# A change to a kernel

A Trainium2 kernel in raw Bass. Each change is traced through the code before it is run; then its result is given, and at the end why.

## The inputs

From the reference program:

~~~python
D_MODEL = 2048
BATCH = 1
SEQ = 512
DEPTH = 1
N_MEM = 256
MEM_HEADS = 4
MEM_HEAD_DIM = 128
MEM_WIDTH = MEM_HEADS * MEM_HEAD_DIM
MLA_HEADS = 8
QK_NOPE = 128
QK_ROPE = 64
V_HEAD = 128
Q_LORA = 512
KV_LORA = 512
ROPE_THETA = 10000.0
MAX_POS_OFFSET = 4096
Q_BLOCK = 128
MLA_WIDTH = MLA_HEADS * V_HEAD
LRU_WIDTH = 1024
LRU_BLOCKS = 8
LRU_BLOCK_DIM = LRU_WIDTH // LRU_BLOCKS
CONV_WIDTH = 4
CONV_PAD_LEFT = 2
LRU_C = 8.0
MIX_WIDTH = MLA_WIDTH + LRU_WIDTH
SPLIT_CQ = Q_LORA
SPLIT_CKV = SPLIT_CQ + KV_LORA
SPLIT_KPE = SPLIT_CKV + QK_ROPE
SPLIT_LRUX = SPLIT_KPE + LRU_WIDTH
IN_WIDTH = SPLIT_LRUX + LRU_WIDTH
PEER_HEADS = 8
N_KEYS = 128
N_EXPERTS = N_KEYS * N_KEYS
PEER_QUERY = 256
PEER_HALF = PEER_QUERY // 2
PEER_TOPK = 16
TOKEN_BLOCK = 128
DN_ALPHA = (2.0 * DEPTH) ** 0.25
DN_BETA = (8.0 * DEPTH) ** -0.25
LN_EPS = 1e-5
RMS_EPS = 1e-6
kernel_name = "hybrid_mla_rglru_peer_encoder"
~~~

The reference program's inputs, by name, type and shape:

~~~text
x: float32 [1, 512, 2048]
mem: float32 [1, 256, 2048]
positions: int32 [1, 512]
in_ln_g: float32 [2048]
in_ln_b: float32 [2048]
w_in: float32 [1, 2048, 3136]
q_norm_g: float32 [1, 512]
w_uq: float32 [1, 512, 1536]
kv_norm_g: float32 [1, 512]
w_ukv: float32 [1, 512, 2048]
conv_w: float32 [1, 4, 1024]
conv_b: float32 [1, 1024]
lru_wa: float32 [1, 2, 8, 128, 128]
lru_ba: float32 [1, 2, 1024]
lru_wx: float32 [1, 2, 8, 128, 128]
lru_bx: float32 [1, 2, 1024]
lru_lambda: float32 [1, 2, 1024]
attn_out_g: float32 [1, 1024]
lru_out_g: float32 [1, 1024]
w_out: float32 [1, 2048, 2048]
ln1_g: float32 [1, 2048]
ln1_b: float32 [1, 2048]
w_mq: float32 [1, 2048, 512]
w_mk: float32 [1, 2048, 512]
w_mv: float32 [1, 2048, 512]
w_mo: float32 [1, 512, 2048]
ln2_g: float32 [1, 2048]
ln2_b: float32 [1, 2048]
w_pq: float32 [1, 2048, 2048]
sub_keys1: float32 [1, 128, 128]
sub_keys2: float32 [1, 128, 128]
peer_u: float32 [1, 16384, 2048]
peer_v: float32 [1, 16384, 2048]
ln3_g: float32 [1, 2048]
ln3_b: float32 [1, 2048]
~~~

## The kernel

This version passes the check below. Parts that the changes do not touch are left out, as marked.

~~~python
import math
from contextlib import ExitStack
import numpy as np
import concourse.bass as bass
from concourse import mybir
F32 = mybir.dt.float32
I32 = mybir.dt.int32
U32 = mybir.dt.uint32
ALU = mybir.AluOpType
ACT = mybir.ActivationFunctionType
AX = mybir.AxisListType.X
P = 128
D = 2048
S = 512
NB = S // P
KT = D // P
MEM = 256
MH = 4
HEADS = 8
NOPE = 128
ROPE = 64
LORA = 512
LW = 1024
NL = LW // P
PH = 8
NK = 128
TOPK = 16
HK = PH * TOPK
HALVES = 2 * PH
CQ, CKV, KPE, LRUX = 512, 1024, 1088, 2112
ALPHA = 2.0 ** 0.25
LN_EPS = 1e-5
RMS_EPS = 1e-6
ATT_SCALE = (NOPE + ROPE) ** -0.5
MEM_SCALE = 128.0 ** -0.5
TW = 1024
NW = 8
BANK = 512
ARENA = 53 * 1000
C_CONVW, C_CONVB, C_BA, C_BX, C_LAM, C_QG, C_KVG, C_AG, C_LG, C_FREQ, C_SIGN = 0, 32, 40, 56, 72, 88, 92, 96, 104, 112, 113
NCOL = 114
TWO_PI_A = 6.28125
TWO_PI_B = float(np.float32(round((2 * math.pi - TWO_PI_A) * 2 ** 20) / 2 ** 20))
TWO_PI_C = float(2 * math.pi - TWO_PI_A - TWO_PI_B)
ROUND = 12582912.0
QUAD = [0, 1, 2, 3]
PE_ORDER = ([f"x1T{q}" for q in QUAD] + ["q", "qT", "sc", "pT", "pv"] + [f"wo{c}" for c in QUAD]
            + [f"x2T{q}" for q in QUAD]
            + ["pq0", "pq1", "pqT0", "pq2", "key0", "pqT1", "pq3", "key1", "pqT2", "key2", "pqT3", "key3"])
TILES_AT = {"q": 8, "wo0": 10, "wo1": 12, "wo2": 14, "wo3": 16, "pq0": 24, "pq1": 32, "pq2": 40, "pq3": 48}
PE_STEPS = [n for n in PE_ORDER if n not in TILES_AT]
ACT_STEPS = (["xs"] + [f"x1T{q}" for q in QUAD] + ["q", "qT", "exp", "pT", "pv"] + [f"x2T{q}" for q in QUAD]
             + ["keep", "pq0", "pq1", "pqT0", "pq2", "key0", "pqT1", "pq3", "key1", "pqT2", "key2", "pqT3", "key3"])
DVE_STEPS = ["max", "prob"] + [f"wo{c}" for c in QUAD] + ["x2"]
PE_AT = {n: k + 1 for k, n in enumerate(PE_STEPS)}
ACT_AT = {n: k + 1 for k, n in enumerate(ACT_STEPS)}
DVE_AT = {n: k + 1 for k, n in enumerate(DVE_STEPS)}
DB = 2
DT = DB * P
ET = 4
GROUPS = P // ET
JG = (NB - DB) * HK // 4
JB = HK // 4
TG = 32
JE, JM, JD = 4, 4, 6
J0 = JE * (NB - 1) + JM
STEPS = [[0, 1], [2], [3, 4], [5]]
assert J0 + JD * GROUPS // 4 == JG
HC = PH // 4
CH = HC * TOPK
class InOrder:
    def __init__(self, eng, sem):
        self.eng, self.sem, self.base, self.k, self.outer = eng, sem, 0, 0, []
    def __call__(self, ins, tick=None):
        ins.then_inc(self.sem, 1)
        self.k += 1
        self.eng.wait_ge(self.sem, self.base + self.k)
        if tick is not None:
            self.eng.sem_inc(tick, 1)
    def enter(self, i, per):
        self.outer.append((self.base + self.k, per))
        self.base, self.k = self.base + self.k + i * per, 0
    def leave(self, count):
        start, per = self.outer.pop()
        assert self.k == per, (self.k, per)
        self.base, self.k = start + count * per, 0
def build(nc, x, memT, pos, cols_d, w_once, w_block, wq_pairs, lru_w, keysT, gains, peer_u, peer_v, peer_ut,
          gates_d, out):
    N_ONCE = w_once.shape[0]
    N_BLOCK = w_block.shape[0]
    DENSE0 = N_ONCE + NB * N_BLOCK
    with ExitStack() as ctx:
        def sem(name):
            return ctx.enter_context(nc.semaphore(name))
        base = nc.sbuf_base
        arena = ctx.enter_context(nc.sbuf_tensor("arena", [P, ARENA], F32))
        at0 = [0]
        at_of = {}
        def place(name, cols, at=None, dt=F32):
            at = at0[0] if at is None else at
            at0[0] = at + cols
            at_of[name] = at
            assert at + cols <= ARENA
            v = arena[:, at:at + cols]
            return v if dt == F32 else v.bitcast(dt)
        X = place("X", NB * D, 0)
        A = place("A", KT * S, 8192)
        KN, V = A[:, 0:4096], A[:, 4096:8192]
        U_RING = A
        Y = place("Y", KT * S, 16384)
        MEMT = Y[:, 0:KT * MEM]
        V_RING = Y
        W = place("W", NW * TW, 24576)
        KM = place("KM", MH * MEM, 32768)
        VM = place("VM", 2 * 512, 33792)
        WD = [place(f"wd{e}", ET * DT, 32768 + e * ET * DT) for e in range(2)]
        C = place("C", 8 * S, 34816)
        GAIN_G, GAIN_B = C[:, 0:D], C[:, D:2 * D]
        at0[0] = 38912
        COLS = place("cols", NCOL)
        IDENT = place("ident", P)
        ONES = place("ones", P)
        KEYS = place("keys", 2 * NK)
        IOTA = place("iota", NK)
        C4 = place("c4", 16)
        SM = place("small", 256)
        IU = [place(f"iu{e}", 4, dt=I32) for e in range(2)]
        IV = [place(f"iv{e}", 4, dt=I32) for e in range(2)]
        DOT = [place(f"dot{e}", 4) for e in range(2)]
        GEL = [place(f"gel{e}", 4) for e in range(2)]
        AV = [place(f"act{e}", 4) for e in range(2)]
        SC = at0[0]
        COS, SINS, KR = (place(n, S) for n in ("cos", "sins", "kr"))
        RS = place("rs", S)
        SQ = [place(f"sq{e}", S) for e in range(2)]
        TMP, TMP2 = place("tmp", S), place("tmp2", S)
        SC2 = at0[0]
        LX = [place(f"lx{e}", S + 4) for e in range(2)]
        XC1 = [place(f"xc{e}", S) for e in range(2)]
        LWT = [place(f"lw{e}", 4 * P) for e in range(2)]
        R_ = [place(f"r{d}", S) for d in range(2)]
        I_ = [place(f"i{d}", S) for d in range(2)]
        D_ = [place(f"d{d}", S) for d in range(2)]
        H_ = [place(f"h{d}", S) for d in range(2)]
        at0[0] = SC2
        WQ = place("wq", 2048)
        QN = [place(f"qn{e}", S) for e in range(2)]
        QR = place("qr", S)
        PM = [place(f"pm{e}", S) for e in range(2)]
        PT = place("pt", 4 * S)
        VH = [place(f"vh{e}", 4 * P) for e in range(2)]
        at0[0] = SC
        XC = place("xc", D)
        XT = place("xT", D)
        PR, PRT = place("pr", 1024), place("prT", 1024)
        QB = [PR[:, e * 512:(e + 1) * 512] for e in range(2)]
        QT, OT = PRT[:, 0:512], PRT[:, 512:1024]
        SK = [place(f"key scores{e}", 512) for e in range(2)]
        CAND = place("cand", CH * TOPK)
        EQ = CAND
        TV = place("top values", 2 * CH)
        TI = place("top index", 2 * CH, dt=U32)
        TIF = place("top index as float", 2 * CH)
        CP = place("chosen places", CH, dt=U32)
        CA = place("first part", CH, dt=U32)
        CB = place("second part", CH, dt=U32)
        CAF, CBF = place("caf", CH), place("cbf", CH)
        S1, S2 = place("s1", CH), place("s2", CH)
        CV, GATE = place("chosen sums", HK), place("gate", HK)
        IDX4 = place("idx", NB * HK, dt=I32)
        GATE4 = place("gates", NB * HK)
        S14, S24 = place("first keys", NB * HK), place("second keys", NB * HK)
        ACC = place("acc", D)
        XT2 = place("xT dense", DB * D, SC)
        TB = arena[:, at_of["first keys"]:at_of["first keys"] + 3 * DT]
        WS = [place("ws0", NK * TG, 34816), place("ws1", NK * TG, at_of["pr"])]
        assert at0[0] <= at_of["idx"]
        OH = [place(f"one-hot{e}", 4 * 2 * NK, 32768 + e * 1024) for e in range(2)]
        at0[0] = at_of["pr"]
        G = [place(f"g{e}", ET * DT) for e in range(2)]
        GL = place("gelu", ET * DT)
        STATS, MV, RSTD, NEWTON = SM[:, 0:24], SM[:, 24:26], SM[:, 26:27], SM[:, 27:28]
        MX, NMX, RSUM, RINV = SM[:, 32:36], SM[:, 36:40], SM[:, 40:44], SM[:, 44:48]
        LM = [SM[:, 64 + 16 * k:80 + 16 * k] for k in range(6)]
        GS, GR = SM[:, 48:56], SM[:, 56:64]
# ... lines 186 to 189 left out
        ps = ctx.enter_context(nc.psum_tensor("ps", [P, 8, BANK], F32))
        def bank(k, n=BANK):
            return ps[:, k, 0:n]
        def col(k):
            return COLS[:, k:k + 1]
# ... lines 195 to 201 left out
        gain0_in, gain1_in, gain2_in, gain3_in = (sem(f"gain{k}_in") for k in range(4))
# ... lines 203 to 220 left out
        t_mm, pt_ev, pv_mm, o_ev, vh_done = sem("t_mm"), sem("pt_ev"), sem("pv_mm"), sem("o_ev"), sem("vh_done")
        o_added = sem("o_added")
        ln1_done = sem("ln1_done")
# ... lines 224 to 239 left out
        def _(sp):
# ... lines 241 to 245 left out
            for b in range(NB):
                sp.dma_start(X[:, b * D:(b + 1) * D], x[b * P:(b + 1) * P, :]).then_inc(x_in[b], 16)
                if b == 0:
                    sp.dma_start(GAIN_G, gains[0:1, :].partition_broadcast(P)).then_inc(gain0_in, 16)
                    sp.dma_start(GAIN_B, gains[1:2, :].partition_broadcast(P)).then_inc(gain0_in, 16)
            sp.dma_start(KEYS, keysT).then_inc(keys_in, 16)
            sp.dma_start(TMP.bitcast(I32), pos.partition_broadcast(P)).then_inc(pos_in, 16)
            with sp.Fori(1, N_ONCE // NW) as i:
                for s in range(NW):
# ... lines 255 to 270 left out
            def ring(k, before, src, split=False):
                s = (DENSE0 + k) % NW
                dst = W[:, s * TW:(s + 1) * TW]
                if split:
                    dst = dst.rearrange("p (t n) -> p t n", t=2)
                sp.wait_ge(w_used, before + (k - NW + 1))
                sp.dma_start(dst, src).then_inc(w_full[s], 16)
            def load_u(g, before):
                for k in range(NW):
                    ring(k, before, peer_ut[bass.ds(g * NW + k, 1), :, :].rearrange("t p n -> p (t n)"))
            def load_v(g, before):
                for k in range(NW):
                    c, m = k // 2, k % 2
                    ring(k, before, v_tiles[bass.ds(g * ET + 2 * m, 2), :, c * 512:(c + 1) * 512
                                            ].rearrange("t p n -> p t n"), True)
            def load_gates(g, par):
                sp.dma_start(WD[par].rearrange("p (g n) -> p g n", g=DT // TG),
                             gates_d[:, :, bass.ds(g * (ET * TG), ET * TG)].rearrange("g p n -> p g n")
                             ).then_inc(wd_in[par], 16)
# ... lines 290 to 301 left out
            load_gates(1, 1)
            sp.dma_start(GAIN_G, gains[6:7, :].partition_broadcast(P)).then_inc(gain3_in, 16)
            sp.dma_start(GAIN_B, gains[7:8, :].partition_broadcast(P)).then_inc(gain3_in, 16)
            with sp.Fori(1, GROUPS // 2) as i:
                for par in range(2):
                    g = i * 2 + par
# ... lines 308 to 317 left out
        def _(pool):
# ... lines 319 to 334 left out
            def copy_v(hp):
                for e in range(2):
                    pool.wait_ge(pv_mm, hp * 2 + (e + 1))
                    pool.sem_inc(pool_tick, 1)
                    pool.tensor_copy(VH[e].rearrange("p (t v) -> p t v", t=4),
                                     V.rearrange("p (t w) -> p t w", t=4)[:, :, bass.ds(hp * 256 + e * P, P)]
                                     ).then_inc(vh_done, 1)
            with pool.Fori(0, HEADS // 2 - 1) as hp:
                copy_v(hp)
                pool.wait_ge(qn_mm, hp * 2 + 2)
                pool.sem_inc(pool_tick, 1)
                pool.dma_start(WQ, wq_pairs[bass.ds(hp + 1, 1), :, :].rearrange("a p n -> p (a n)")
                               ).then_inc(wq_full, 16)
            copy_v(HEADS // 2 - 1)
            pool.wait_ge(qn_mm, HEADS)
            pool.dma_start(GAIN_G, gains[2:3, :].partition_broadcast(P)).then_inc(gain1_in, 16)
            pool.dma_start(GAIN_B, gains[3:4, :].partition_broadcast(P)).then_inc(gain1_in, 16)
            pool.wait_ge(ln1_done, NB)
            pool.dma_start(GAIN_G, gains[4:5, :].partition_broadcast(P)).then_inc(gain2_in, 16)
            pool.dma_start(GAIN_B, gains[5:6, :].partition_broadcast(P)).then_inc(gain2_in, 16)
            def index(dst, j, ready, n):
                pool.tensor_copy(dst, IDX4[:, bass.ds(j * 4, 4)]).then_inc(ready, 1)
                pool.wait_ge(ready, n)
                pool.sem_inc(pool_tick, 1)
            def row(ring, table, idx, s, full, free, need):
                pool.wait_ge(free, need)
                pool.sem_inc(pool_tick, 1)
                pool.indirect_dma_start(ring[:, s * D:(s + 1) * D], None, table,
                                        bass.IndirectOffsetOnAxis(ap=idx[:, s:s + 1], axis=0)
                                        ).then_inc(full[s], 16)
            def rows(j, par, last=False):
                if not last:
                    index(IU[1 - par], j + 1, iu_set, j + 2)
                index(IV[par], j, iv_set, j + 1)
                for s in range(4):
                    if not last:
                        row(U_RING, peer_u, IU[1 - par], s, u_full, u_free, j * 4 + (s + 5))
                    row(V_RING, peer_v, IV[par], s, v_full, v_free, j * 4 + (s + 1))
            pool.wait_ge(routed, 1)
            index(IU[0], 0, iu_set, 1)
            for s in range(4):
                row(U_RING, peer_u, IU[0], s, u_full, u_free, s + 1)
            with pool.Fori(0, JG // 2 - 1) as i:
                for par in range(2):
                    rows(i * 2 + par, par)
# ... lines 380 to 382 left out
        def _(pe):
            def tile_wait(t, ahead=0):
                pe.wait_ge(w_full[t % NW], ahead * (16 // NW) + 16 * (t // NW + 1))
            def tile(t):
                return W[:, (t % NW) * TW:(t % NW + 1) * TW]
            pe.sem_inc(t_mm, 2)
            pe.sem_inc(pv_mm, 2)
            pe.sem_inc(oh_free, 2)
            pe.wait_ge(mem_in, 16)
# ... lines 392 to 424 left out
            def from_x0(out_ap, t, ahead):
                for half in range(2):
                    tile_wait(t + half, ahead)
                    for k in range(8):
                        kt = half * 8 + k
                        last = pe.matmul(out_ap, tile(t + half)[:, k * P:(k + 1) * P], A[:, kt * S:(kt + 1) * S],
                                         start=(kt == 0), stop=(kt == KT - 1))
                    last.then_inc(w_used, 1)
# ... lines 433 to 457 left out
            def squares(first, count, b):
                for r in range(count):
                    pe.wait_ge(rms_sq, first + r + 1)
                    pe.matmul(bank(b), ONES, SQ[(first + r) % 2], start=(r == 0), stop=(r == count - 1)
                              ).then_inc(rms_mm, 1)
# ... lines 463 to 491 left out
            with pe.Fori(0, HEADS // 2) as hp:
# ... lines 493 to 501 left out
                def scores(n):
                    e, qb = n // 4, n % 4
                    pe.wait_ge(exp_done, hp * 8 + (n + 1))
                    if n == 0:
                        pe.wait_ge(qr_done, hp + 2)
                        pe.wait_ge(qn_ev, hp * 2 + 1)
                    if n == 4:
                        pe.wait_ge(qn_ev, hp * 2 + 2)
                    pe.matmul(bank(4 + n % 2), QN[e][:, qb * P:(qb + 1) * P], KN[:, bass.ds(hp * 1024 + e * S, S)],
                              start=True, stop=False)
                    pe.matmul(bank(4 + n % 2), QR[e * 64:(e + 1) * 64, qb * P:(qb + 1) * P],
                              KR[e * 64:(e + 1) * 64, :], start=False, stop=True).then_inc(s_mm, 1)
                def turn(n):
                    pe.wait_ge(p_done, hp * 8 + (n + 1))
                    pe.wait_ge(pt_ev, hp * 8 + (n + 1))
                    for k in range(4):
                        last = pe.transpose(ps[:, 6 + n % 2, k * P:(k + 1) * P], PM[n % 2][:, k * P:(k + 1) * P], IDENT)
                    last.then_inc(t_mm, 1)
                def values(e):
                    pe.wait_ge(pt_ev, hp * 8 + (4 * e + 6))
                    pe.wait_ge(vh_done, hp * 2 + (e + 1))
                    for k in range(4):
                        last = pe.matmul(bank(e), VH[e][:, k * P:(k + 1) * P], PT[:, k * S:(k + 1) * S],
                                         start=(k == 0), stop=(k == 3))
                    last.then_inc(pv_mm, 1)
                pe.wait_ge(qn_ev, hp * 2 + 2)
                scores(0)
# ... lines 529 to 537 left out
            pe.wait_ge(rms_done, 4)
            pe.wait_ge(o_ev, HEADS + 2)
            with pe.Fori(0, 2) as i:
                for cc in range(2):
# ... lines 542 to 554 left out
                def did(ins, name):
                    ins.then_inc(e_mm, 1)
                    order.append(name)
                def seen(name):
                    pe.wait_ge(e_ev, b * len(ACT_STEPS) + ACT_AT[name])
                def told(name):
                    pe.wait_ge(e_dv, b * len(DVE_STEPS) + DVE_AT[name])
                order = []
                tt = [N_ONCE]
                def wtile():
                    tile_wait(tt[0], b * N_BLOCK)
                    return tile(tt[0])
                def used(ins):
                    ins.then_inc(w_used, 1)
                    tt[0] += 1
                def turned(src, q, name):
                    for k in range(4):
                        kt = 4 * q + k
                        last = pe.transpose(ps[:, 4 + q, k * P:(k + 1) * P], src[:, kt * P:(kt + 1) * P], IDENT)
                    did(last, name)
# ... lines 575 to 652 left out
            def dense_tile(k, before):
                t = DENSE0 + k
                pe.wait_ge(w_full[t % NW], before * (16 // NW) + (16 * (t // NW + 1)))
                return tile(t)
            xt2 = XT2.rearrange("p (b k t) -> p b k t", b=DB, k=KT)
            def all_u(g, par, before):
                pe.wait_ge(gl_done, g * 2 + 2)
                for et in range(ET):
                    for half in range(2):
                        w = dense_tile(2 * et + half, before)
                        for k in range(8):
                            kt = half * 8 + k
                            last = pe.matmul(ps[:, par * 2 + et // 2, (et % 2) * DT:(et % 2 + 1) * DT],
                                             w[:, k * P:(k + 1) * P], xt2[:, :, kt, :],
                                             start=(kt == 0), stop=(kt == KT - 1))
                        last.then_inc(w_used, 1)
            def all_v(g, par, before):
                pe.wait_ge(g_ready, g + 2)
                for c in QUAD:
                    pe.wait_ge(x_added, g * 8 + (2 * c + 2))
                    for m in range(2):
                        w = dense_tile(2 * c + m, before)
                        for tb in range(DB):
                            for t in range(2):
                                et = 2 * m + t
                                last = pe.matmul(bank(4 + (c % 2) * 2 + tb), G[par][:, et * DT + tb * P:et * DT + (tb + 1) * P],
                                                 w[:, t * 512:(t + 1) * 512], start=(et == 0), stop=(et == ET - 1))
                        last.then_inc(w_used, 1)
# ... lines 681 to 713 left out
        def _(act):
            def tick():
                act.sem_inc(act_tick, 1)
            def evict(dst, src):
                return act.activation(dst, src, ACT.Copy)
# ... lines 719 to 743 left out
            with act.Fori(0, NL // 2) as i:
# ... lines 745 to 748 left out
                for e in range(2):
# ... lines 750 to 770 left out
                    last.then_inc(u_ready, 1)
            with act.Fori(0, 2) as i:
                for j in range(4):
                    act.wait_ge(w_used, i * 8 + (48 + 2 * j + 2))
                    tick()
                    evict(C[:, bass.ds(i * 2048 + j * S, S)], ps[:, bass.ds(i * 4 + j, 1), :].rearrange("p a n -> p (a n)")
                          ).then_inc(l2_ev, 1)
            def squares(first, count, src):
                for r in range(first, first + count):
                    if r >= 2:
                        act.wait_ge(rms_mm, r - 1)
                    act.activation(SQ[r % 2], src[:, (r - first) * S:(r - first + 1) * S], ACT.Square
                                   ).then_inc(rms_sq, 1)
            act.wait_ge(l2_ev, 8)
            squares(0, 4, C)
            squares(4, 4, C[:, 4 * S:8 * S])
            for hh in range(HEADS // 2):
                act.wait_ge(w_used, 68 + hh + 1)
                for h in (2 * hh, 2 * hh + 1):
# ... lines 790 to 794 left out
            act.wait_ge(lru_done, NL + 1)
            with act.Fori(0, HEADS // 2) as hp:
                for e in range(2):
                    act.wait_ge(qn_mm, hp * 2 + (e + 1))
                    evict(QN[e], bank(e)).then_inc(qn_ev, 1)
                def exp(n):
                    act.wait_ge(nmx_done, hp * 8 + (n + 1))
                    act.wait_ge(t_mm, hp * 8 + (n + 1))
                    act.activation(PM[n % 2], bank(4 + n % 2), ACT.Exp, bias=NM2[n % 2], scale=ATT_SCALE,
                                   accum_out=RSM2[n % 2]).then_inc(exp_done, 1)
                def turned(n):
                    act.wait_ge(t_mm, hp * 8 + (n + 3))
                    if n % 4 == 0:
                        act.wait_ge(pv_mm, hp * 2 + (n // 4 + 2))
                    qb = n % 4
                    evict(PT.rearrange("p (k s) -> p k s", k=4)[:, :, qb * P:(qb + 1) * P],
                          bank(6 + n % 2).rearrange("p (k s) -> p k s", k=4)).then_inc(pt_ev, 1)
                def output(e):
                    act.wait_ge(pv_mm, hp * 2 + (e + 3))
                    tick()
                    evict(Y[:, bass.ds(hp * 1024 + e * S, S)], bank(e)).then_inc(o_ev, 1)
                exp(0)
                for n in range(1, 8):
                    exp(n)
                    if n == 5:
                        output(0)
                    turned(n - 1)
                turned(7)
                output(1)
            act.wait_ge(o_ev, HEADS + 2)
            squares(8, 8, Y)
            squares(16, 8, Y[:, 8 * S:16 * S])
            act.wait_ge(ln1_done, NB)
            def gate_exps(n):
                act.wait_ge(top_done, n)
                act.activation(GATE, GATE, ACT.Exp).then_inc(gate_exp, 1)
            def gelu_rows(j, par):
                act.wait_ge(u_free, j * 4 + 8)
                act.wait_ge(act_done, j + 1)
                act.activation(GEL[par], DOT[par], ACT.Gelu).then_inc(gel_done, 1)
            def steps(b, names, between=None):
                def product(name):
                    if name in TILES_AT:
                        act.wait_ge(w_used, b * N_BLOCK + (N_ONCE + TILES_AT[name]))
                    else:
                        act.wait_ge(e_mm, b * len(PE_STEPS) + PE_AT[name])
                for name in names:
                    if name == "xs":
                        last = evict(XC, X[:, bass.ds(b * D, D)])
                    elif name[:3] in ("x1T", "x2T"):
                        q = int(name[3])
                        product(name)
                        last = evict(XT[:, q * 512:(q + 1) * 512], bank(4 + q))
                    elif name == "keep":
                        act.wait_ge(e_ev, b * len(ACT_STEPS) + ACT_AT["x2T3"])
                        tick()
                        last = evict(X[:, bass.ds(b * D, D)], XC)
                    elif name in ("q", "pq0", "pq1", "pq2", "pq3"):
                        product(name)
                        c = 0 if name == "q" else int(name[2]) % 2
                        last = evict(QB[c], bank(4 + c))
                    elif name == "qT":
                        product(name)
                        last = evict(QT, bank(5))
                    elif name[:3] == "pqT":
                        product(name)
                        last = evict(QT, bank(6))
                    elif name == "exp":
                        act.wait_ge(e_dv, b * len(DVE_STEPS) + DVE_AT["max"])
                        for h in range(MH):
                            last = act.activation(PR[:, h * MEM:(h + 1) * MEM],
                                                  ps[:, 6 + h // 2, (h % 2) * MEM:(h % 2 + 1) * MEM], ACT.Exp,
                                                  bias=NMX[:, h:h + 1], scale=MEM_SCALE, accum_out=RSUM[:, h:h + 1])
                    elif name == "pT":
                        product(name)
                        last = evict(PRT, ps[:, 4:6, :].rearrange("p a n -> p (a n)"))
                    elif name == "pv":
                        product(name)
                        last = evict(OT, bank(6))
                    elif name[:3] == "key":
                        product(name)
                        c = int(name[3])
                        act.wait_ge(sk_free, b * 4 + (c + 1))
                        last = evict(SK[c % 2], bank(7))
                    last.then_inc(e_ev, 1)
                    if between and name in between:
                        gelu_rows(*between[name])
            HEAD = ACT_STEPS[:ACT_AT["qT"]]
            TAIL = ACT_STEPS[ACT_AT["qT"]:]
            steps(0, HEAD)
            steps(0, TAIL)
            act.wait_ge(e_ev, ACT_AT["keep"])
            act.activation(ACC, X[:, 0:D], ACT.Copy, scale=ALPHA).then_inc(acc_ready, 1)
            steps(1, HEAD)
            gate_exps(1)
            gelu_rows(0, 0)
            def with_rows(b, j, after):
                steps(b, TAIL, {"pv": (j + 1, 1), "pq0": (j + 2, 0), "pqT0": (j + 3, 1)})
                after()
                gelu_rows(j + 4, 0)
                gate_exps(b + 1)
            with act.Fori(0, NB - 2) as i:
                with_rows(i + 1, i * JE, lambda: steps(i + 2, HEAD))
            def dense_tokens():
                for n in range(4 * DB):
                    act.wait_ge(xt_mm, n + 1)
                    evict(XT2[:, n * 512:(n + 1) * 512], bank(n % 4)).then_inc(xt_ev, 1)
                act.activation(X[:, 2 * D:4 * D], X[:, 2 * D:4 * D], ACT.Copy, scale=ALPHA).then_inc(scaled, 1)
            with_rows(NB - 1, (NB - 2) * JE, dense_tokens)
            gelu_rows(J0 - 3, 1)
            gelu_rows(J0 - 2, 0)
            act.wait_ge(tb_mm, 1)
            evict(TB, ps[:, 4:6, :].rearrange("p a n -> p (a n)")[:, 0:3 * DT]).then_inc(tb_ev, 1)
            for half in range(2):
                with act.Fori(half * (DT // TG // 4), (half + 1) * (DT // TG // 4)) as i:
                    for par in range(2):
                        act.wait_ge(ws_free, i * 2 + (par + 1))
                        with act.Fori(0, 4) as k:
                            for h in range(2):
                                act.wait_ge(oh_free, i * 16 + k * 2 + (par * 8 + h + 3))
                                tick()
                                evict(WS[par].rearrange("p (a t) -> p a t", t=TG)[:, :, bass.ds(k * 8 + 4 * h, 4)],
                                      bank(6 + h).rearrange("p (t a) -> p a t", t=4)).then_inc(ws_ev, 1)
                gelu_rows(J0 - 1 + half, 1 - half)
            def gelu_dense(g, par, before):
                act.wait_ge(g_ready, g + 1)
                for k in range(2):
                    act.wait_ge(w_used, before + (DENSE0 + 4 * k + 4))
                    act.activation(GL[:, k * 512:(k + 1) * 512], bank(par * 2 + k), ACT.Gelu).then_inc(gl_done, 1)
            def four_groups(i, switch=False, last=False):
                for k in range(4):
                    def rows(n):
                        j = i * JD + (J0 + n + 1)
                        if last and n == JD - 1:
                            return
                        gelu_rows(j, (J0 + n + 1) % 2)
                        if switch and j == JB:
                            act.wait_ge(y_ready, 1)
                            act.activation(ACC, X[:, D:2 * D], ACT.Copy, scale=ALPHA).then_inc(acc_ready, 1)
# ... lines 934 to 943 left out
            four_groups(2, switch=True)
            with act.Fori(3, GROUPS // 4 - 1) as i:
                four_groups(i)
            four_groups(GROUPS // 4 - 1, last=True)
        @block.vector
        def _(dve):
            link = InOrder(dve, dve_done)
            def tick():
                dve.sem_inc(dve_tick, 1)
            def rsqrt(y, v, t):
                link(dve.tensor_scalar(y.bitcast(I32), v.bitcast(I32), 1, None, ALU.logical_shift_right))
                link(dve.tensor_scalar(y.bitcast(I32), y.bitcast(I32), -1.0, float(0x5f3759df), ALU.mult, ALU.add))
                for _ in range(3):
                    link(dve.tensor_tensor(t, y, y, ALU.mult))
                    link(dve.tensor_tensor(t, t, v, ALU.mult))
                    link(dve.tensor_scalar(t, t, -0.5, 1.5, ALU.mult, ALU.add))
                    link(dve.tensor_tensor(y, y, t, ALU.mult))
            def norm(src, dst, gain, bias, hold=None):
                for k in range(4):
                    last = dve.bn_stats(STATS[:, 6 * k:6 * k + 6], src[:, k * 512:(k + 1) * 512])
                link(last, hold)
                link(dve.bn_aggr(MV, STATS))
                link(dve.tensor_scalar(MV[:, 1:2], MV[:, 1:2], LN_EPS, None, ALU.add))
                rsqrt(RSTD, MV[:, 1:2], NEWTON)
                link(dve.tensor_scalar(dst, src, MV[:, 0:1], RSTD, ALU.subtract, ALU.mult))
                link(dve.tensor_tensor(dst, dst, gain, ALU.mult))
                return dve.tensor_tensor(dst, dst, bias, ALU.add)
# ... lines 971 to 1007 left out
            for b in range(NB):
                dve.wait_ge(x_in[b], 16)
                xb = X[:, b * D:(b + 1) * D]
                norm(xb, xb, GAIN_G, GAIN_B).then_inc(ln0_done, 1)
            dve.wait_ge(consts_set, 5)
            with dve.Fori(0, NL // 2) as i:
# ... lines 1014 to 1016 left out
                    def cw(k):
                        return COLS[:, bass.ds(i * 2 + (C_CONVW + k * NL + e), 1)]
# ... lines 1019 to 1026 left out
                for e in range(2):
# ... lines 1028 to 1048 left out
                    dve.tensor_tensor(gate, gate, H_[0], ALU.mult).then_inc(lru_done, 1)
                link.leave(NL // 2)
            def rms(units, b, count, gains_at, region):
                dve.wait_ge(rms_mm, units)
                link(dve.tensor_scalar(TMP2, bank(b), 1.0 / (count * P), RMS_EPS, ALU.mult, ALU.add))
                rsqrt(RS, TMP2, TMP)
                for k in range(count):
                    r = region[:, k * S:(k + 1) * S]
                    last = dve.scalar_tensor_tensor(out=r, in0=r, scalar=col(gains_at + k), in1=RS,
                                                    op0=ALU.mult, op1=ALU.mult)
                last.then_inc(rms_done, 1)
# ... lines 1060 to 1065 left out
            dve.tensor_tensor(KR, KR, TMP, ALU.add).then_inc(kr_done, 1)
            with dve.Fori(0, HEADS // 2) as hp:
                link.enter(hp, 1 + 8 * 2)
                dve.wait_ge(qpe_mm, hp + 1)
# ... lines 1070 to 1072 left out
                def row_max(n):
                    dve.wait_ge(s_mm, hp * 8 + (n + 1))
                    link(dve.tensor_reduce(MX2[n % 2], bank(4 + n % 2), AX, ALU.max))
                    dve.tensor_scalar(NM2[n % 2], MX2[n % 2], -ATT_SCALE, None, ALU.mult).then_inc(nmx_done, 1)
                row_max(0)
                for n in range(8):
# ... lines 1079 to 1081 left out
                    link(dve.reciprocal(RI2[n % 2], RSM2[n % 2]))
                    dve.tensor_scalar(PM[n % 2], PM[n % 2], RI2[n % 2], None, ALU.mult).then_inc(p_done, 1)
                link.leave(HEADS // 2)
            rms(16, 2, 8, C_AG, Y)
            rms(24, 3, 8, C_LG, Y[:, 8 * S:16 * S])
            with dve.Fori(0, 2) as i:
                for cc in range(2):
                    dve.wait_ge(w_used, i * 16 + (76 + 8 * cc + 8))
                    for b in range(NB):
                        xs = X[:, bass.ds(i * 1024 + (b * D + cc * 512), 512)]
                        dve.scalar_tensor_tensor(out=xs, in0=xs, scalar=ALPHA, in1=bank(4 * cc + b),
                                                 op0=ALU.mult, op1=ALU.add).then_inc(o_added, 1)
            dve.wait_ge(o_added, 24)
            dve.wait_ge(gain1_in, 32)
            for b in range(NB):
                xb = X[:, b * D:(b + 1) * D]
                norm(xb, xb, GAIN_G, GAIN_B).then_inc(ln1_done, 1)
            dve.wait_ge(gain2_in, 32)
            def block_stage(b, between=None):
                def evicted(name):
                    dve.wait_ge(e_ev, b * len(ACT_STEPS) + ACT_AT[name])
                dve.wait_ge(e_mm, b * len(PE_STEPS) + PE_AT["sc"])
                link(dve.tensor_reduce(MX, ps[:, 6:8, :].rearrange("p a (c m) -> p (a c) m", m=MEM), AX, ALU.max))
                dve.tensor_scalar(NMX, MX, -MEM_SCALE, None, ALU.mult).then_inc(e_dv, 1)
                evicted("exp")
                link(dve.reciprocal(RINV, RSUM))
                pr = PR.rearrange("p (h m) -> p h m", h=MH)
                dve.tensor_tensor(pr, pr, RINV.unsqueeze(2).broadcast_to([P, MH, MEM]), ALU.mult).then_inc(e_dv, 1)
                if between:
                    between()
                for c in QUAD:
                    dve.wait_ge(w_used, b * N_BLOCK + (N_ONCE + TILES_AT[f"wo{c}"]))
                    xs = XC[:, c * 512:(c + 1) * 512]
                    dve.scalar_tensor_tensor(out=xs, in0=xs, scalar=ALPHA, in1=bank(4 + c),
                                             op0=ALU.mult, op1=ALU.add).then_inc(e_dv, 1)
                dve.wait_ge(e_dv, b * len(DVE_STEPS) + DVE_AT["wo3"])
                norm(XC, XC, GAIN_G, GAIN_B, dve_tick).then_inc(e_dv, 1)
            def routing(b, c):
                def top16(src, width, vals, idxs, count):
                    for half in range(2):
                        def at(t, n):
                            return t[:, n * TOPK + half * 8:n * TOPK + half * 8 + 8]
                        for n in range(count):
                            last = dve.max(at(vals, n), src[:, n * width:(n + 1) * width])
                        link(last, dve_tick)
                        for n in range(count):
                            last = dve.max_index(at(idxs, n), at(vals, n), src[:, n * width:(n + 1) * width])
                        link(last, dve_tick)
                        if half == 0:
                            for n in range(count):
                                w = src[:, n * width:(n + 1) * width]
                                last = dve.match_replace(w, at(vals, n), w, -3.0e38)
                            link(last, dve_tick)
                dve.wait_ge(e_ev, b * len(ACT_STEPS) + ACT_AT[f"key{c}"])
                tick()
                top16(SK[c % 2], NK, TV, TI, 2 * HC)
                dve.sem_inc(sk_free, 1)
                tv = TV.rearrange("p (h t k) -> p h t k", t=2, k=TOPK)
                shape = [P, HC, TOPK, TOPK]
                def four(t):
                    return t.rearrange("p (h k a) -> p h k a", h=HC, k=TOPK)
                link(dve.tensor_tensor(four(CAND), tv[:, :, 0, :].unsqueeze(3).broadcast_to(shape),
                                       tv[:, :, 1, :].unsqueeze(2).broadcast_to(shape), ALU.add), dve_tick)
                top16(CAND, TOPK * TOPK, CV[:, c * CH:(c + 1) * CH], CP, HC)
                dve.tensor_scalar(CA, CP, 4, None, ALU.logical_shift_right)
                dve.tensor_scalar(CB, CP, 15, None, ALU.bitwise_and)
                link(dve.tensor_copy(TIF, TI))
                dve.tensor_copy(CAF, CA)
                link(dve.tensor_copy(CBF, CB))
                tif = TIF.rearrange("p (h t k) -> p h t k", t=2, k=TOPK)
                iota = IOTA[:, 0:TOPK].unsqueeze(1).unsqueeze(1).broadcast_to(shape)
                for half, place_f, number in ((0, CAF, S1), (1, CBF, S2)):
                    link(dve.tensor_tensor(four(EQ), place_f.rearrange("p (h k) -> p h k", k=TOPK).unsqueeze(3)
                                           .broadcast_to(shape), iota, ALU.is_equal))
                    link(dve.tensor_tensor(four(EQ), four(EQ), tif[:, :, half, :].unsqueeze(2).broadcast_to(shape),
                                           ALU.mult))
                    link(dve.tensor_reduce(number, EQ.rearrange("p (n a) -> p n a", a=TOPK), AX, ALU.add))
                here = bass.ds(b * HK + c * CH, CH)
                dve.scalar_tensor_tensor(out=IDX4[:, here], in0=S1, scalar=float(NK), in1=S2, op0=ALU.mult, op1=ALU.add)
                dve.tensor_scalar(S14[:, here], S1, 1.0, None, ALU.mult)
                link(dve.tensor_scalar(S24[:, here], S2, 1.0, None, ALU.mult))
            cv = CV.rearrange("p (h k) -> p h k", k=TOPK)
            gate = GATE.rearrange("p (h k) -> p h k", k=TOPK)
            def below_top():
                dve.tensor_tensor(gate, cv, cv[:, :, 0:1].broadcast_to([P, PH, TOPK]), ALU.subtract
                                  ).then_inc(top_done, 1)
            def gates(b):
                dve.wait_ge(gate_exp, b + 1)
                link(dve.tensor_reduce(GS, gate, AX, ALU.add))
                link(dve.reciprocal(GR, GS))
                dve.tensor_tensor(GATE4[:, bass.ds(b * HK, HK)].rearrange("p (h k) -> p h k", k=TOPK), gate,
                                  GR.unsqueeze(2).broadcast_to([P, PH, TOPK]), ALU.mult).then_inc(routed, 1)
            block_stage(0)
            for c in range(4):
                routing(0, c)
            below_top()
            gates(0)
            def dot(j, par, s, b):
                dve.wait_ge(u_full[s], j * 16 + 16)
                r = U_RING[:, s * D:(s + 1) * D]
                dve.tensor_tensor_reduce(r, r, X[:, b * D:(b + 1) * D], 1.0, 0.0, ALU.mult, ALU.add,
                                         DOT[par][:, s:s + 1]).then_inc(u_free, 1)
            def add_row(j, par, s):
                dve.wait_ge(v_full[s], j * 16 + 16)
                dve.wait_ge(v_free, j * 4 + (s + 4))
                dve.scalar_tensor_tensor(out=ACC, in0=V_RING[:, s * D:(s + 1) * D], scalar=AV[par][:, s:s + 1],
                                         in1=ACC, op0=ALU.mult, op1=ALU.add).then_inc(v_free, 1)
            def step(j, par, b):
                if b is not None:
                    dot(j + 1, 1 - par, 0, b)
                dve.wait_ge(gel_done, j + 1)
                dve.tensor_tensor(AV[par], GEL[par], GATE4[:, bass.ds(j * 4, 4)], ALU.mult).then_inc(act_done, 1)
                if b is not None:
                    dot(j + 1, 1 - par, 1, b)
                dve.wait_ge(act_done, j + 3)
                add_row(j, par, 0)
                for s in (1, 2):
                    if b is not None:
                        dot(j + 1, 1 - par, s + 1, b)
                    add_row(j, par, s)
                add_row(j, par, 3)
            for s in range(4):
                dot(0, 0, s, 0)
            dve.wait_ge(acc_ready, 1)
            with dve.Fori(0, NB - 1) as i:
                link.enter(i, 103)
                block_stage(i + 1, lambda: step(i * JE, 0, 0))
                step(i * JE + 1, 1, 0)
                step(i * JE + 2, 0, 0)
                routing(i + 1, 0)
                routing(i + 1, 1)
                step(i * JE + 3, 1, 0)
                routing(i + 1, 2)
                routing(i + 1, 3)
                below_top()
                gates(i + 1)
                link.leave(NB - 1)
            step(J0 - 4, 0, 0)
            step(J0 - 3, 1, 0)
            dve.wait_ge(routed, NB)
            dve.wait_ge(tb_ev, 1)
            turned = TB.rearrange("p (a t) -> p a t", a=3)
            for half in range(2):
                first = half * (DT // 16)
                with dve.Fori(first, first + DT // 16) as i:
                    link.enter(i - first if first else i, 2)
                    for h in range(2):
# ... lines 1229 to 1234 left out
                        dve.tensor_tensor(oh[:, 0], oh[:, 0],
                                          turned[:, 2, here].unsqueeze(2).broadcast_to([P, 4, NK]), ALU.mult
                                          ).then_inc(oh_ready, 1)
                    link.leave(DT // 16)
                step(J0 - 2 + half, half, 0)
            def weigh(g, par, n):
                dve.wait_ge(gl_done, g * 2 + 6)
                dve.wait_ge(wd_in[par], n)
                dve.tensor_tensor(G[par].rearrange("p (e g t) -> p e g t", e=ET, t=TG),
                                  GL.rearrange("p (e g t) -> p e g t", e=ET, t=TG),
                                  WD[par].rearrange("p (g e t) -> p e g t", e=ET, t=TG), ALU.mult).then_inc(g_ready, 1)
            def add_dense(before, chunks):
                for c in chunks:
                    dve.wait_ge(w_used, before + (DENSE0 + 2 * c + 2))
                    for tb in range(DB):
                        xs = X[:, (NB - DB + tb) * D + c * 512:(NB - DB + tb) * D + (c + 1) * 512]
                        dve.tensor_tensor(xs, xs, bank(4 + (c % 2) * 2 + tb), ALU.add).then_inc(x_added, 1)
            def four_groups(i, b, switch=False, last=False):
                for k in range(4):
# ... lines 1254 to 1256 left out
                    def rows(n):
# ... lines 1258 to 1261 left out
                        if last and n == JD - 1:
                            block = None
                        step(j, (J0 + n) % 2, block)
                        if switch and j + 1 == JB:
                            dve.wait_ge(gain3_in, 32)
                            dve.wait_ge(v_free, JB * 4 + 4)
                            norm(ACC, X[:, 0:D], GAIN_G, GAIN_B, dve_tick).then_inc(y_ready, 1)
                            dve.wait_ge(acc_ready, 2)
                    rows(STEPS[k][0])
# ... lines 1271 to 1284 left out
            dve.wait_ge(v_free, JG * 4 + 4)
            norm(ACC, X[:, D:2 * D], GAIN_G, GAIN_B, dve_tick).then_inc(y_ready, 1)
            add_dense((2 * GROUPS - 1) * NW, QUAD)
            dve.wait_ge(x_added, GROUPS * 8 + 4)
            for b in (2, 3):
                norm(X[:, b * D:(b + 1) * D], X[:, b * D:(b + 1) * D], GAIN_G, GAIN_B, dve_tick).then_inc(y_ready, 1)
def kernel(**a):
    import concourse.bacc as bacc
    from concourse.bass_utils import run_bass_kernel_spmd as run
    def f(name):
        return np.asarray(a[name])
    def tiles(w):
        k, n = w.shape[0] // P, w.shape[1]
        t = w.reshape(k, P, n).transpose(1, 0, 2).reshape(P, k * n)
        return t.reshape(P, -1, TW).transpose(1, 0, 2)
    def columns(v):
        return v.reshape(-1, P).T
# ... lines 1302 to 1351 left out
    args = [nc.dram_tensor(k, v.shape, mybir.dt.from_np(v.dtype), kind="ExternalInput").ap() for k, v in arrays.items()]
    out = nc.dram_tensor("y", (S, D), F32, kind="ExternalOutput").ap()
    gates_d = nc.dram_tensor("dense_gates", (DT // TG, P, NK * TG), F32, kind="Internal").ap()
# ... lines 1355 to 1358 left out
~~~

## The check

Each version is built for the chip and then run in the instruction-level simulator with its race detector on. The run must end, and the outputs must be finite and agree with the reference within bounds. A version can fail by a data race, a semaphore race, a deadlock, NaN or inf, wrong values, a read of memory that it has not written, or a refusal by the build. The simulator fills memory that was never written with NaN and refuses most reads of bytes that still belong to an earlier tile.

## Change 1, to the kernel above

~~~diff
--- before.py
+++ after.py
@@ -116,6 +116,7 @@
         WD = [place(f"wd{e}", ET * DT, 32768 + e * ET * DT) for e in range(2)]
         C = place("C", 8 * S, 34816)
         GAIN_G, GAIN_B = C[:, 0:D], C[:, D:2 * D]
+        GAIN1_G, GAIN1_B = A[:, 0:D], A[:, D:2 * D]
         at0[0] = 38912
         COLS = place("cols", NCOL)
         IDENT = place("ident", P)
@@ -347,11 +348,11 @@
                                ).then_inc(wq_full, 16)
             copy_v(HEADS // 2 - 1)
             pool.wait_ge(qn_mm, HEADS)
-            pool.dma_start(GAIN_G, gains[2:3, :].partition_broadcast(P)).then_inc(gain1_in, 16)
-            pool.dma_start(GAIN_B, gains[3:4, :].partition_broadcast(P)).then_inc(gain1_in, 16)
-            pool.wait_ge(ln1_done, NB)
             pool.dma_start(GAIN_G, gains[4:5, :].partition_broadcast(P)).then_inc(gain2_in, 16)
             pool.dma_start(GAIN_B, gains[5:6, :].partition_broadcast(P)).then_inc(gain2_in, 16)
+            pool.wait_ge(pv_mm, HEADS + 2)
+            pool.dma_start(GAIN1_G, gains[2:3, :].partition_broadcast(P)).then_inc(gain1_in, 16)
+            pool.dma_start(GAIN1_B, gains[3:4, :].partition_broadcast(P)).then_inc(gain1_in, 16)
             def index(dst, j, ready, n):
                 pool.tensor_copy(dst, IDX4[:, bass.ds(j * 4, 4)]).then_inc(ready, 1)
                 pool.wait_ge(ready, n)
@@ -824,7 +825,6 @@
             act.wait_ge(o_ev, HEADS + 2)
             squares(8, 8, Y)
             squares(16, 8, Y[:, 8 * S:16 * S])
-            act.wait_ge(ln1_done, NB)
             def gate_exps(n):
                 act.wait_ge(top_done, n)
                 act.activation(GATE, GATE, ACT.Exp).then_inc(gate_exp, 1)
@@ -840,6 +840,8 @@
                         act.wait_ge(e_mm, b * len(PE_STEPS) + PE_AT[name])
                 for name in names:
                     if name == "xs":
+                        act.wait_ge(ln1_done, b + 1)
+                        tick()
                         last = evict(XC, X[:, bass.ds(b * D, D)])
                     elif name[:3] in ("x1T", "x2T"):
                         q = int(name[3])
@@ -889,7 +891,7 @@
             gate_exps(1)
             gelu_rows(0, 0)
             def with_rows(b, j, after):
-                steps(b, TAIL, {"pv": (j + 1, 1), "pq0": (j + 2, 0), "pqT0": (j + 3, 1)})
+                steps(b, TAIL, {"pv": (j + 1, 1), "pq0": (j + 2, 0), "key1": (j + 3, 1)})
                 after()
                 gelu_rows(j + 4, 0)
                 gate_exps(b + 1)
@@ -1093,11 +1095,12 @@
                                                  op0=ALU.mult, op1=ALU.add).then_inc(o_added, 1)
             dve.wait_ge(o_added, 24)
             dve.wait_ge(gain1_in, 32)
-            for b in range(NB):
+            def first_norm(b):
                 xb = X[:, b * D:(b + 1) * D]
-                norm(xb, xb, GAIN_G, GAIN_B).then_inc(ln1_done, 1)
+                norm(xb, xb, GAIN1_G, GAIN1_B).then_inc(ln1_done, 1)
+            first_norm(0)
             dve.wait_ge(gain2_in, 32)
-            def block_stage(b, between=None):
+            def soft(b):
                 def evicted(name):
                     dve.wait_ge(e_ev, b * len(ACT_STEPS) + ACT_AT[name])
                 dve.wait_ge(e_mm, b * len(PE_STEPS) + PE_AT["sc"])
@@ -1107,8 +1110,7 @@
                 link(dve.reciprocal(RINV, RSUM))
                 pr = PR.rearrange("p (h m) -> p h m", h=MH)
                 dve.tensor_tensor(pr, pr, RINV.unsqueeze(2).broadcast_to([P, MH, MEM]), ALU.mult).then_inc(e_dv, 1)
-                if between:
-                    between()
+            def second_norm(b):
                 for c in QUAD:
                     dve.wait_ge(w_used, b * N_BLOCK + (N_ONCE + TILES_AT[f"wo{c}"]))
                     xs = XC[:, c * 512:(c + 1) * 512]
@@ -1171,7 +1173,10 @@
                 link(dve.reciprocal(GR, GS))
                 dve.tensor_tensor(GATE4[:, bass.ds(b * HK, HK)].rearrange("p (h k) -> p h k", k=TOPK), gate,
                                   GR.unsqueeze(2).broadcast_to([P, PH, TOPK]), ALU.mult).then_inc(routed, 1)
-            block_stage(0)
+            soft(0)
+            second_norm(0)
+            for b in range(1, NB):
+                first_norm(b)
             for c in range(4):
                 routing(0, c)
             below_top()
@@ -1200,22 +1205,28 @@
                         dot(j + 1, 1 - par, s + 1, b)
                     add_row(j, par, s)
                 add_row(j, par, 3)
+            def rest(b, j):
+                step(j, 0, 0)
+                second_norm(b)
+                step(j + 1, 1, 0)
+                routing(b, 0)
+                step(j + 2, 0, 0)
+                routing(b, 1)
+                routing(b, 2)
+                step(j + 3, 1, 0)
+                routing(b, 3)
+                below_top()
+                gates(b)
+            soft(1)
             for s in range(4):
                 dot(0, 0, s, 0)
             dve.wait_ge(acc_ready, 1)
-            with dve.Fori(0, NB - 1) as i:
+            with dve.Fori(0, NB - 2) as i:
                 link.enter(i, 103)
-                block_stage(i + 1, lambda: step(i * JE, 0, 0))
-                step(i * JE + 1, 1, 0)
-                step(i * JE + 2, 0, 0)
-                routing(i + 1, 0)
-                routing(i + 1, 1)
-                step(i * JE + 3, 1, 0)
-                routing(i + 1, 2)
-                routing(i + 1, 3)
-                below_top()
-                gates(i + 1)
-                link.leave(NB - 1)
+                rest(i + 1, i * JE)
+                soft(i + 2)
+                link.leave(NB - 2)
+            rest(NB - 1, (NB - 2) * JE)
             step(J0 - 4, 0, 0)
             step(J0 - 3, 1, 0)
             dve.wait_ge(routed, NB)
~~~

### Trace

1. The diff, hunk by hunk.
   - New views GAIN1_G = A[:, 0:2048] and GAIN1_B = A[:, 2048:4096], arena columns 8192 to 12288, over KN and U_RING slots 0 and 1.
   - Pool: gains 4 and 5 go to GAIN_G/GAIN_B (gain2_in) after qn_mm 8. Gains 2 and 3 go to GAIN1 (gain1_in) after pv_mm 10. The Pool wait on ln1_done 4 goes.
   - ACT: the single wait ln1_done 4 goes. "xs" now waits ln1_done b + 1, then ticks. The third gelu_rows of with_rows moves from "pqT0" to "key1".
   - DVE: the ln1 norms are split, first_norm(0) before block 0 and 1 to 3 after second_norm(0). block_stage becomes soft and second_norm. soft(1) goes before the four first dots, the loop runs NB - 2 = 2 trips of rest(i + 1) and soft(i + 2), and rest(3) follows.

2. Is KN still being read when GAIN1 lands? `pe.sem_inc(pv_mm, 2)` seeds 2, and `values` adds one per head, so 10 means head 7's value matmul has completed. The `values` of the last head needs pt_ev 8 * 3 + 9 = 33, beyond the turning of every scores block of hp 3. Matmuls complete in program order per the Trainium skill (TensorE page). KN's last read is behind that semaphore.

3. Is GAIN1 overwritten before its last reader? The U ring slots 0 and 1 share the bytes. Pool's first row is behind `pool.wait_ge(routed, 1)`, raised by gates(0), which DVE issues after first_norm(3). DVE is strict FIFO, and many link waits of routing(0, c) lie between. That closes it.

4. Is gain2 early in C safe? The old code put gain1 in the same columns after the same `pool.wait_ge(qn_mm, HEADS)`. The readers of gain2 are second_norm calls after `dve.wait_ge(gain2_in, 32)`, and first_norm no longer reads C. The 32 is two transfers of 16, waited for in full.

5. Does the removed ACT wait on ln1_done 4 uncover anything? XC lies over cos, sins, kr, rs, the SQ buffers. "xs" for b = 0 waits ln1_done 1, raised after `dve.wait_ge(o_added, 24)`, thus after the rms passes and after the output matmuls. For b = 1, 2, 3 it waits 2, 3, 4, each raised by the norm of that block. X rows are therefore finished when copied. first_norm(1..3) writes X rows 1 to 3, while ACT's "keep" and ACC of block 0 touch X row 0 only.

6. Link counts. The loop body previously held the two links of the attention half, the norm's links, four routings and gates, asserted as 103. rest plus soft holds the same calls once each, so `assert self.k == per` holds. leave(2) sets the base to start + 206, and rest(3) counts on statically from there. The build is content here.

7. Now the cross-engine order at the start of block 1. DVE issues, after gates(0):
   `soft(1)`, then `for s in range(4): dot(0, 0, s, 0)`, then `dve.wait_ge(acc_ready, 1)`.
   Inside soft(1): wait e_mm for "sc" of block 1, reduce, raise e_dv "max", then `evicted("exp")`, which is wait e_ev >= 1 * len(ACT_STEPS) + ACT_AT["exp"].
   ACT_STEPS has 1 + 4 + 5 + 4 + 1 + 12 = 27 entries. "exp" is number 8 (xs 1, x1T 2 to 5, q 6, qT 7). The wait is e_ev >= 35.

8. What does ACT do up to 35? steps(0, HEAD) and steps(0, TAIL) give 27. The acc activation raises acc_ready only. `steps(1, HEAD)` is ACT_STEPS[:7] and brings e_ev to 34. Next come `gate_exps(1)` and `gelu_rows(0, 0)`, and only then the loop whose first trip starts steps(1, TAIL) with "exp". So the 35th increment lies behind gelu_rows(0, 0).

9. Does gelu_rows(0, 0) depend on DVE work behind soft(1)? Its lines are `act.wait_ge(u_free, j * 4 + 8)`, value 8, and `act.wait_ge(act_done, j + 1)`, value 1. u_free is raised once per dot. The seed is on a line left out. Pool's uses fix it: prologue row s waits s + 1, so it must pass at s = 3 before any dot, a seed of at least 4; the refill of slot s for j = 0 waits s + 5, which must mean dot s of group 0 is done, a seed of 4. ACT's 8 is then 4 + 4 dots, and GEL must follow those dots, since it reads DOT[0]. So 8 needs all four dot(0, 0, s, 0), which are behind soft(1) on DVE.

10. Can either side get past another way? e_ev has no printed source other than ACT's steps, and the e_mm and "max" steps of soft(1) do not help it. PE can produce "sc" of block 1 from HEAD's evictions, so DVE gets to the "exp" wait and stops there. ACT passes gate_exps(1), since below_top for block 0 has run, and stops at u_free 8 with the count at 4. DVE is in order and cannot issue the dots ahead. ACT waits for DVE's dots, DVE waits for ACT's exp: a cycle. Before the change the dots came before block_stage(1), so it was open.

11. Do later trips have the same cycle? After rest(1), soft(2) needs exp of block 2. ACT reaches that after gelu_rows(4, 0), needing u_free 24, that is 20 dots for groups 0 to 4. step(3) inside rest(1) does dot(4), ahead of soft(2). gate_exps(2) needs below_top in rest(1), also ahead. Only the prologue is closed on itself.

12. The move of gelu_rows(j + 3) to "key1": it needs u_free 20 at j = 0, dots of group 3, done in step(2), which precedes routing(1) on DVE. routing(1) wants key1's eviction, issued before that gelu. step(3) follows routing(2), and key2 follows the gelu on ACT. No second cycle is visible there.

13. Weighing: memory reuse of A and C is ordered, counts agree, and the per-block ln1_done waits cover X. The cycle in steps 7 to 10 is met on every schedule, at block 1, before any output is written. No race found earlier in the printed lines would come first. The forecast is that the run stops with ACT at u_free 8 and DVE at e_ev 35.

Verdict before the run: it deadlocks (chance of passing: 3 in 100).

### Result

The version deadlocked.

~~~text
DeadlockException: Deadlock detected!
simulate(): machine quiescent with 31 timeline(s) still parked — deadlock:
  core 0 I-2058: parked on SemWait { wait: SyncWait { sync_type: semaphore, id: 165, ant_name: Some("e_dv"), wait_mode: sem_ge_reg, wait_value: None, wait_reg: Some("PE_tmp_2055") }, receive_overhead_ns: 29 }
  core 0 I-3477: parked on SemWait { wait: SyncWait { sync_type: semaphore, id: 174, ant_name: Some("u_free"), wait_mode: sem_ge_imm, wait_value: Some(8), wait_reg: None }, receive_overhead_ns: 4 }
  core 0 I-5571: parked on SemWait { wait: SyncWait { sync_type: semaphore, id: 164, ant_name: Some("e_ev"), wait_mode: sem_ge_imm, wait_value: Some(35), wait_reg: None }, receive_overhead_ns: 7 }
[cut]
~~~

## Trying a fix

Steps 7 to 10 found it. The message's `e_ev` 35 is DVE's `evicted("exp")` wait inside `soft(1)`, and `u_free` 8 is ACT's wait in `gelu_rows(0, 0)`. The four first dots must precede `soft(1)` on DVE, as they preceded `block_stage(1)`.

~~~diff
--- before.py
+++ after.py
@@ -1218,8 +1218,8 @@
                 below_top()
                 gates(b)
-            soft(1)
             for s in range(4):
                 dot(0, 0, s, 0)
             dve.wait_ge(acc_ready, 1)
+            soft(1)
             with dve.Fori(0, NB - 2) as i:
                 link.enter(i, 103)
~~~

The dots need only Pool's rows behind `routed` 1, so `u_free` reaches 8, ACT passes to `exp` of block 1, and `soft(1)` gets `e_ev` 35. In later trips, `step(j + 3, 1, 0)` supplies the dots before the next `soft`. Link counts stay at 103, since `soft(1)` remains outside the loop. The remaining risk is a race, likely over the reused A columns or a left-out wait, which the deadlock could have hidden. Chance of passing: 85 in 100.

The patched version passed the check.

The run confirms that the order of `soft(1)` and the four first dots was the fault and that the forecast race did not show; the "left-out wait" there was a guess. It is a pass in the simulator, as the patched version was not run on a chip. The patch cures the fault. It gives up only the place of `soft(1)` ahead of the four first dots. With it, `soft(1)`, `soft(2)` and `soft(3)` stand in DVE's stream where the first half of `block_stage` stood before the change: after the four first dots, and after `gates(1)` and `gates(2)`.

## Why change 1 failed

The deciding rule is that each engine issues its own stream in order. The Trainium skill's PSUM page calls the ScalarE and VectorE queues strict FIFO, and its page on debugging hangs lists unsatisfiable semaphore waits as a cause. A chip would therefore hang too (not run).

Before the change, the dots stood ahead of `block_stage(i + 1, ...)`, and that order protected these lines. `acc_ready` is raised before `steps(1, HEAD)`, so DVE's wait on it closes no cycle.

The trace in hindsight. The forecast of the trace was right, and steps 7 to 10 decided it.

Step 2 is false in "8 * 3 + 9 = 33": `hp * 8 + (4 * e + 6)` with hp 3 and e 1 is 34. The conclusion stands.

Step 5 is false in "XC lies over cos, sins, kr, rs, the SQ buffers": XC has 2048 columns, exactly the four 512-column buffers cos to rs; the SQ buffers lie under XT.

Step 9 inferred the u_free seed of 4 from Pool's waits, since its line is left out. The patched version's pass bears out steps 3, 4, 6, 11 and 12 in their conclusions, for the simulator.

To carry over. When a stage is split and its first half is moved earlier in one engine's stream, take each wait in it and list what the producing engine must pass before that increment; none of it may need work that now stands behind the moved half.
